# A change to a kernel

A Trainium2 kernel in Tile for eight cores. Each change is traced through the code before it is run; then its result is given, and at the end why.

## The inputs

From the reference program:

~~~python
D_MODEL = 1024
BATCH = 1
SEQ = 1024
DEPTH = 1
HEAD_DIM = 64
ATTN_HEADS = 8
ATTN_WIDTH = ATTN_HEADS * HEAD_DIM
ROPE_DIM = HEAD_DIM // 4
ROPE_THETA = 500000.0
DILATED_PATTERNS = ((128, 1), (512, 4), (2048, 16))
HG_HEADS = 4
HG_EXPAND = 128
HG_VDIM = 128
HG_KDIM = HG_HEADS * HG_EXPAND
HG_WIDTH = HG_HEADS * HG_VDIM
HG_CHUNK = 64
MIX_WIDTH = ATTN_WIDTH + HG_WIDTH
IN_SIZES = (ATTN_WIDTH, ATTN_WIDTH, ATTN_WIDTH, HG_KDIM, HG_KDIM, HG_WIDTH, HG_WIDTH)
IN_COLS = sum(IN_SIZES)
D_FF = 2816
EPS = 1e-6
NEG_INF = -1e30
kernel_name = 'hymba_longnet_hgrn2_macaron_block'
_drawn_inputs = setup_float32
def setup_float32(seed: int = 0) -> dict:
    key = jax.random.key(0)
    ks = jax.random.split(key, 20)
    f32 = jnp.float32
    def nrm(k, shape, fan_in):
        return jax.random.normal(k, shape, f32) * (fan_in ** -0.5)
    def gain(k, shape):
        return 1.0 + 0.02 * jax.random.normal(k, shape, f32)
    return {
        'x': jax.random.normal(ks[0], (BATCH, SEQ, D_MODEL), f32),
        'ffn1_norm': gain(ks[1], (DEPTH, D_MODEL)),
        'ffn1_w1': nrm(ks[2], (DEPTH, D_MODEL, D_FF), D_MODEL),
        'ffn1_w3': nrm(ks[3], (DEPTH, D_MODEL, D_FF), D_MODEL),
        'ffn1_w2': nrm(ks[4], (DEPTH, D_FF, D_MODEL), D_FF),
        'mix_norm': gain(ks[5], (DEPTH, D_MODEL)),
        'w_in': nrm(ks[6], (DEPTH, D_MODEL, IN_COLS), D_MODEL),
        'q_norm': gain(ks[7], (DEPTH, HEAD_DIM)),
        'k_norm': gain(ks[8], (DEPTH, HEAD_DIM)),
        'hg_lb_logits': 0.1 * jax.random.normal(ks[9], (DEPTH + 1, HG_KDIM), f32),
        'hg_out_norm': gain(ks[10], (DEPTH, HG_VDIM)),
        'w_out': nrm(ks[11], (DEPTH, MIX_WIDTH, D_MODEL), MIX_WIDTH),
        'ffn2_norm': gain(ks[12], (DEPTH, D_MODEL)),
        'ffn2_w1': nrm(ks[13], (DEPTH, D_MODEL, D_FF), D_MODEL),
        'ffn2_w3': nrm(ks[14], (DEPTH, D_MODEL, D_FF), D_MODEL),
        'ffn2_w2': nrm(ks[15], (DEPTH, D_FF, D_MODEL), D_FF),
    }
def setup_float32(seed=0):
    import zlib
    import numpy as np
    out = dict(_drawn_inputs(seed))
    spreads = {}
    factors = {'ffn1_norm': 5.018,
     'mix_norm': 3.17,
     'q_norm': 8.0,
     'k_norm': 8.0,
     'hg_out_norm': 6.46,
     'ffn2_norm': 7.812}
    for name, (base, spread) in spreads.items():
        noise = np.random.default_rng([zlib.crc32(name.encode()), seed]).standard_normal(out[name].shape)
        drawn = base * np.exp(spread * noise) if base else spread * noise
        out[name] = __import__('jax').numpy.asarray(drawn.astype(out[name].dtype))
    for name, factor in factors.items():
        out[name] = (out[name] * factor).astype(out[name].dtype)
    return out
def setup_inputs():
    return {k: jnp.asarray(v).astype(jnp.bfloat16) for k, v in setup_float32(0).items()}
~~~

## The kernel

This version passes the check below.

~~~python
import math
import ml_dtypes
import numpy as np
import concourse.bass as bass
import concourse.tile as tile
from concourse import mybir
from concourse.libnrt import PhysicalAddress, get_dma_mask_from_physical
from concourse.replica_groups import logical_to_physical_core_id
BF = mybir.dt.bfloat16
F32 = mybir.dt.float32
ALU = mybir.AluOpType
ACTF = mybir.ActivationFunctionType
GROUP = [list(range(8))]
EPS = 1e-6
S = 1024
D = 1024
FL = 1408
NJ = FL // 128
def input_shard_spec():
    return {
        "ffn1_w1": (None, None, "hbm"),
        "ffn1_w3": (None, None, "hbm"),
        "ffn1_w2": (None, "hbm", None),
        "ffn2_w1": (None, None, "hbm"),
        "ffn2_w3": (None, None, "hbm"),
        "ffn2_w2": (None, "hbm", None),
    }
def _constants():
    bf = ml_dtypes.bfloat16
    c = {}
    blk = np.kron(np.eye(2), np.ones((64, 64)))
    rot = np.zeros((128, 128), np.float32)
    for b in (0, 64):
        for i in range(8):
            rot[b + i + 8, b + i] = -1.0
            rot[b + i, b + i + 8] = 1.0
    s_, t_ = np.meshgrid(np.arange(128), np.arange(128), indexing="ij")
    mask = (s_ // 64 == t_ // 64) & (s_ <= t_)
    c["pack"] = np.concatenate([blk, rot, mask], axis=1).astype(bf)
    inv = np.float32(500000.0) ** (-np.arange(0, 16, 2, dtype=np.float32) / np.float32(16))
    ang = np.arange(S, dtype=np.float32)[None, :] * inv[:, None].astype(np.float32)
    c["rope"] = np.concatenate([np.concatenate([f(ang)] * 2) for f in (np.cos, np.sin)], axis=1).astype(np.float32)
    d = np.arange(128)[:, None] - (np.arange(S)[None, :] - 896)
    cnt = (
        ((d >= 0) & (d <= 128)).astype(np.float64)
        + ((d >= 0) & (d <= 512) & (d % 4 == 0))
        + ((d >= 0) & (d % 16 == 0))
    )
    c["logc"] = np.where(cnt > 0, np.log(np.maximum(cnt, 1)), -1e30).astype(np.float32)
    return c
def kernel(tc, ins, outs):
    nc = tc.nc
    out = outs[0]
    con = {k: nc.inline_tensor(v, name="c_" + k) for k, v in _constants().items()}
    with tc.sbuf_pool(name="sb", bufs=1) as sb, tc.sbuf_pool(name="wk", bufs=1) as wk, \
            tc.psum_pool(name="ps", bufs=1) as pp:
        with tc.manual_schedule(engines={mybir.EngineType.SP, mybir.EngineType.Pool}):
            _body(tc, nc, ins, out, con, sb, wk, pp)
def _body(tc, nc, ins, out, con, sb, wk, pp):
    mm, act, dve, pool = nc.tensor.matmul, nc.scalar.activation, nc.vector, nc.gpsimd
    cnt = [0]
    def nm(s):
        cnt[0] += 1
        return f"{s}{cnt[0]}"
    BANKS = {"bk": 3, "n": 2, "mx": 3}
    def psum(shape, tag, dt=F32):
        return pp.tile(shape, dt, name=nm(tag), tag=tag, bufs=BANKS[tag])
    def tmp(shape, dt, tag, bufs=1):
        return wk.tile(shape, dt, name=nm(tag), tag=tag, bufs=bufs)
    w_in = ins["w_in"]
    pid = nc.sync.partition_id()
    par = (pid // 2) * 2 + 1 - pid % 2
    head = pid // 2
    recvY = [sb.tile([128, 512], BF, name=f"recvY{c}") for c in range(2)]
    hA = [wk.tile([128, 8, 512], BF, name=f"hA{c}", tag=f"hA{c}", bufs=1) for c in range(2)]
    mr = [sb.tile([128, 8, 64], BF, name=f"mr{c}") for c in range(2)]
    h2 = [sb.tile([128, 2, 8, 64], BF, name=f"h2{c}") for c in range(2)]
    recvZ = [sb.tile([64, 1024], BF, name=f"recvZ{c}") for c in range(2)]
    PIECES = (((0, 512), (512, 512)), ((0, 512), (512, 256), (768, 256)))
    oAll = [[nc.dram_tensor(f"oAll{c}{o}", [8, 64, w], BF) for o, w in PIECES[c]] for c in range(2)]
    shared = [t[:] for t in recvY + hA + mr] + [t[:, 1] for t in h2] + [t[:] for t in recvZ]
    shared += [o[:, :, :] for c in range(2) for o in oAll[c]]
    nwr = sb.tile([32, 128], BF, name="nwr")
    ident = sb.tile([128, 128], BF, name="ident")
    pack = sb.tile([128, 3, 128], BF, name="pack")
    blk, rotT, mask = (pack[:, i] for i in range(3))
    rope = sb.tile([128, 2, S], F32, name="rope")
    cos, sin = rope[:, 0], rope[:, 1]
    logc = sb.tile([128, S], F32, name="logc")
    onesb = sb.tile([128, 128], BF, name="onesb")
    ones = sb.tile([128, 128], BF, name="ones")
    eps = sb.tile([128, 1], F32, name="eps")
    one1 = sb.tile([128, 1], F32, name="one1")
    nwa = sb.tile([8, 128], BF, name="nwa")
    nc.scalar.dma_start(out=nwa[:], in_=ins["ffn1_norm"][0].rearrange("(k p) -> k p", p=128))
    xo = tmp([128, 2, D], BF, "k4", 2)
    x3 = ins["x"][0].rearrange("(c r) d -> c r d", c=2)
    apid = nc.scalar.partition_id()
    apar = (apid // 2) * 2 + 1 - apid % 2
    nc.sync.dma_start(out=xo[:, 0], in_=x3[:, bass.ds(pid * 64, 64), :])
    nc.scalar.dma_start(out=xo[:, 1], in_=x3[:, bass.ds(apar * 64, 64), :])
    nc.scalar.preload_act_table_set("natural_log_exp_and_others")
    pool.memset(ident[:], 0.0)
    pool.affine_select(out=ident[:], in_=ident[:], compare_op=ALU.not_equal, fill=1.0, base=0,
                       pattern=[[-1, 128]], channel_multiplier=1)
    dve.memset(nwr[:], 0.0)
    dve.memset(ones[:], 1.0)
    dve.memset(onesb[:], 1.0)
    dve.memset(onesb[0:64], 0.0)
    dve.memset(eps[:], EPS)
    dve.memset(one1[:], 1.0)
    ahead = apid // 2
    nc.scalar.dma_start(out=nwr[25:27, :], in_=ins["hg_lb_logits"][:, bass.ds(ahead * 128, 128)])
    for i, n in ((1, "mix_norm"), (2, "ffn2_norm")):
        pool.dma_start(out=nwr[i * 8:(i + 1) * 8, :], in_=ins[n][0].rearrange("(k p) -> k p", p=128))
    pool.dma_start(out=nwr[24:25, 0:64], in_=ins["q_norm"][0:1, :])
    pool.dma_start(out=nwr[24:25, 64:128], in_=ins["k_norm"][0:1, :])
    pool.dma_start(out=nwr[27:28, :], in_=ins["hg_out_norm"][0:1, :])
    pool.dma_start(out=nwr[28:29, 0:64], in_=ins["hg_out_norm"][0:1, 64:128])
    pool.dma_start(out=nwr[28:29, 64:128], in_=ins["hg_out_norm"][0:1, 0:64])
    qT = sb.tile([128, S], BF, name="qT")
    kT = sb.tile([128, S], BF, name="kT")
    va = sb.tile([128, 8, 64], BF, name="va")
    ibd = sb.tile([128, 8, 2, 64], BF, name="ibd")
    itk = sb.tile([128, 8, 64], BF, name="itk")
    stf = [sb.tile([128, 9, 64], F32, name="stf0")] * 2
    pool.memset(ibd[:], 0.0)
    pool.memset(stf[0][:, 0], 0.0)
    pool.memset(rope[:, 0], 1.0)
    pool.memset(rope[:, 1], 0.0)
    ident2 = sb.tile([128, 128], BF, name="ident2")
    CB = ((0, 256), (256, 384), (640, 384), (1024, 384))
    FW = {1: {}, 2: {}}
    def load_up(n, bi):
        o, w = CB[bi]
        for nmw in ("w1", "w3"):
            t = wk.tile([128, 8, w], BF, name=nm(nmw), tag=f"{nmw}b{bi}", bufs=1)
            nc.sync.dma_start(
                out=t[:], in_=ins[f"ffn{n}_{nmw}"][0, :, o:o + w].rearrange("(k p) f -> p k f", p=128))
            for jj in range(w // 128):
                FW[n][nmw, o // 128 + jj] = t[:, :, jj * 128:(jj + 1) * 128]
    def load_down(n):
        w2 = wk.tile([128, NJ, D], BF, name=nm("w2"), tag="w2", bufs=1)
        for d0 in (0, 512):
            nc.sync.dma_start(
                out=w2[:, :, d0:d0 + 512],
                in_=ins[f"ffn{n}_w2"][0, :, d0:d0 + 512].rearrange("(j p) d -> p j d", p=128))
        FW[n]["w2"] = w2
    for bi in range(4):
        load_up(1, bi)
    load_down(1)
    def col_slice(t, lo, base, n):
        nc.sync.dma_start(out=t[:, :, lo:lo + n],
                          in_=w_in[0, :, bass.ds(base, n)].rearrange("(k p) f -> p k f", p=128))
    wqk = sb.tile([128, 8, 128], BF, name="wqk")
    whf = sb.tile([128, 8, 128], BF, name="whf")
    whq = sb.tile([128, 8, 128], BF, name="whq")
    wvi = sb.tile([128, 8, 128], BF, name="wvi")
    tick = sb.tile([1, 8], BF, name="tick")
    col_slice(wqk, 0, pid * 64, 64)
    col_slice(wqk, 64, pid * 64 + 512, 64)
    col_slice(whf, 0, head * 128 + 2048, 128)
    def after(i, ap):
        nc.sync.dma_start(out=tick[:, i:i + 1], in_=ap)
    nw = sb.tile([128, 32], F32, name="nw")
    na = sb.tile([128, 8], F32, name="na")
    xT = sb.tile([128, 8, 128], BF, name="xT")
    xw = tmp([128, 8, 256], BF, "xw")
    sq1 = tmp([128, 8, 256], BF, "k4", 2)
    hx = tmp([128, 8, 256], BF, "hx")
    nap = psum([128, 8], "n", BF)
    nc.tensor.transpose(nap[:], nwa[:], ident[0:8, 0:8])
    dve.tensor_copy(na[:], nap[:])
    for g in range(4):
        tp = psum([128, 2, 256], "bk", BF)
        for kk in range(2):
            for o in range(2):
                k = g * 2 + kk
                nc.tensor.transpose(tp[:, kk, o * 128:(o + 1) * 128], xo[:, o, k * 128:(k + 1) * 128], ident[:])
        for kk in range(2):
            k = g * 2 + kk
            dve.tensor_scalar(xw[:, k], tp[:, kk], na[:, k:k + 1], None, ALU.mult)
        act(sq1[:, g * 2:g * 2 + 2], tp[:], ACTF.Square)
        act(xT[:, g * 2:g * 2 + 2], tp[:, :, 0:128], ACTF.Copy)
    def rstd_from(ss, shape, n, rtag="nf"):
        r = tmp(shape, F32, rtag, 7 if rtag == "f512" else 3)
        act(r[:], ss, ACTF.Ln, scale=1.0 / n, bias=eps[0:shape[0]])
        act(r[:], r[:], ACTF.Exp, scale=-0.5)
        return r
    ssp = psum([128, 256], "n")
    for k in range(8):
        mm(ssp[:], ones[:], sq1[:, k], start=(k == 0), stop=(k == 7))
    r1 = rstd_from(ssp[:], [128, 256], D)
    for g in range(4):
        gs = slice(g * 2, g * 2 + 2)
        dve.tensor_tensor(hx[:, gs], xw[:, gs], r1[:].unsqueeze(1).to_broadcast([128, 2, 256]), ALU.mult)
    def swiglu(h1, h3, dst, shape):
        xc = tmp(shape, F32, "sg", 4)
        e = tmp(shape, F32, "sg", 4)
        dve.tensor_scalar(xc[:], h1, -40.0, None, ALU.max)
        act(e[:], xc[:], ACTF.Exp, scale=-1.0)
        act(e[:], e[:], ACTF.Ln, bias=one1[:])
        act(e[:], e[:], ACTF.Exp, scale=-1.0)
        dve.tensor_tensor(xc[:], xc[:], e[:], ALU.mult)
        dve.tensor_tensor(dst, xc[:], h3, ALU.mult)
    with tc.collective(replica_groups=GROUP, shared_outs=shared, sems=20) as cc:
        sems = list(cc.sems)
        def pair_send(dst, src):
            s_ = sems.pop()
            n = 0
            for arm in tc.SwitchCoreId([mybir.EngineType.Pool], n=128):
                pa = PhysicalAddress.from_phys(logical_to_physical_core_id(arm.logical ^ 1, arm.node_id_4))
                m = get_dma_mask_from_physical(arm.pa.phys, pa.phys)
                n = max(n, bin(m).count("1"))
                cc.remote_dma(dst, src, remote_sem=s_, pid=pa.pnc, routing_id=pa.rid, dma_engine_mask=m)
            cc.wait_inc(s_, n, acquire=[dst])
        def bcast(dst, src, repeat=None, rearrange=None):
            s_ = sems.pop()
            kw = {"repeat": repeat} if repeat else {"rearrange": rearrange}
            inc = cc.remote_dma_broadcast_einops(dst, src, remote_sem=s_, **kw)
            cc.wait_inc(s_, inc, acquire=[dst])
        a1 = tmp([128, NJ, 256], BF, "a")
        a1v = a1[:].rearrange("p j (o c t) -> p j c o t", o=2, c=2)
        xTv = xT[:].rearrange("p k (c t) -> p c k t", c=2)
        hxv = hx[:].rearrange("p k (o c t) -> p k c o t", o=2, c=2)
        def up1(j):
            src = xw if j < 2 else hx
            ph = psum([128, 2, 256], "bk")
            for i, w in enumerate(("w1", "w3")):
                for k in range(8):
                    mm(ph[:, i], FW[1][w, j][:, k], src[:, k], start=(k == 0), stop=(k == 7))
            if j < 2:
                hr = tmp([128, 2, 256], F32, "nf", 3)
                dve.tensor_tensor(hr[:], ph[:], r1[:].unsqueeze(1).to_broadcast([128, 2, 256]), ALU.mult)
                ph = hr
            swiglu(ph[:, 0], ph[:, 1], a1[:, j], [128, 256])
        def up_chunk(n, j0, j1, rhs, dst):
            nj = j1 - j0
            ph = psum([128, nj, 2, 2, 64], "bk")
            for jj in range(nj):
                for i, w in enumerate(("w1", "w3")):
                    for k in range(8):
                        mm(ph[:, jj, i], FW[n][w, j0 + jj][:, k], rhs(k), start=(k == 0), stop=(k == 7))
            swiglu(ph[:, :, 0], ph[:, :, 1], dst, [128, nj, 2, 64])
        for j in range(2):
            up1(j)
        nwp = psum([128, 32], "n", BF)
        nc.tensor.transpose(nwp[:], nwr[:], ident[0:32, 0:32])
        dve.tensor_copy(nw[:], nwp[:])
        qkw = sb.tile([128, 1], F32, name="qkw")
        dve.tensor_scalar(qkw[0:64], nw[0:64, 24:25], 0.125, None, ALU.mult)
        dve.tensor_copy(qkw[64:128], nw[64:128, 24:25])
        lbd = sb.tile([128, 4], F32, name="lbd")
        dve.tensor_tensor(lbd[:, 0:1], nw[:, 26:27], nw[:, 25:26], ALU.subtract)
        dve.tensor_scalar(lbd[:, 0:1], lbd[:, 0:1], 40.0, -40.0, ALU.min, ALU.max)
        act(lbd[:, 1:2], lbd[:, 0:1], ACTF.Exp, scale=-1.0)
        act(lbd[:, 1:2], lbd[:, 1:2], ACTF.Ln, bias=one1[:])
        dve.tensor_tensor(lbd[:, 2:3], lbd[:, 0:1], lbd[:, 1:2], ALU.add)
        lb = sb.tile([128, 1], F32, name="lb")
        lnk = sb.tile([128, 1], F32, name="lnk")
        act(lb[:], lbd[:, 2:3], ACTF.Exp, scale=-1.0)
        dve.tensor_scalar(lnk[:], lbd[:, 1:2], -1.0, None, ALU.mult)
        dve.tensor_scalar(ident2[:], ident[:], 2.0, None, ALU.mult)
        for j in range(2, 8):
            up1(j)
        JA = ((8, 10), (10, 11))
        def up1c(c):
            for j0, j1 in JA:
                up_chunk(1, j0, j1, lambda k: hxv[:, k, c], a1v[:, j0:j1, c])
        x1 = [sb.tile([128, 8, 64], F32, name=f"x1{c}") for c in range(2)]
        ysend = [tmp([128, 8, 64], BF, "b512", 7) for c in range(2)]
        def w2_part(c):
            ys = []
            for g in range(2):
                y = psum([128, 4, 2, 64], "bk")
                for d in range(4):
                    for j in range(NJ):
                        mm(y[:, d], FW[1]["w2"][:, j, (g * 4 + d) * 128:(g * 4 + d + 1) * 128], a1v[:, j, c],
                           start=(j == 0), stop=(j == NJ - 1))
                gs = slice(g * 4, g * 4 + 4)
                act(ysend[c][:, gs], y[:, :, 1], ACTF.Copy)
                dve.scalar_tensor_tensor(x1[c][:, gs], y[:, :, 0], 0.5, xTv[:, c, gs], ALU.mult, ALU.add)
            pair_send(recvY[c][:], ysend[c][:].rearrange("p k t -> p (k t)"))
        def norm_own(src, dst, wcol):
            xw_ = tmp([128, 8, 64], F32, "nf", 3)
            sq = tmp([128, 8, 64], BF, "nb", 4)
            act(sq[:], src, ACTF.Square)
            dve.tensor_tensor(xw_[:], src, nw[:, wcol:wcol + 8].unsqueeze(2).to_broadcast([128, 8, 64]), ALU.mult)
            ss = psum([128, 64], "n")
            for k in range(8):
                mm(ss[:], ones[:], sq[:, k], start=(k == 0), stop=(k == 7))
            r = rstd_from(ss[:], [128, 64], D)
            dve.tensor_tensor(dst, xw_[:], r[:].unsqueeze(1).to_broadcast([128, 8, 64]), ALU.mult)
        hS = [sb.tile([128, 8, 64], BF, name=f"hS{c}") for c in range(2)]
        def mixnorm(c):
            dve.scalar_tensor_tensor(x1[c][:], recvY[c][:].rearrange("p (k t) -> p k t", k=8), 0.5, x1[c][:],
                                     ALU.mult, ALU.add)
            norm_own(x1[c][:], hS[c][:], 8)
            bcast(hA[c][:], hS[c][:].rearrange("p k t -> p (k t)"), repeat="R p f -> S p R f")
        up1c(0)
        w2_part(0)
        after(0, recvY[0][0:1, 0:1])
        col_slice(whq, 0, head * 128 + 1536, 128)
        col_slice(wvi, 0, pid * 64 + 1024, 64)
        col_slice(wvi, 64, pid * 64 + 2560, 64)
        nc.sync.dma_start(out=pack[:], in_=con["pack"].rearrange("p (i m) -> p i m", i=3))
        for b in (0, 64):
            nc.sync.dma_start(out=rope[b:b + 16], in_=con["rope"].rearrange("p (i m) -> p i m", i=2))
        wg = [None, None]
        mixnorm(0)
        up1c(1)
        w2_part(1)
        after(1, recvY[1][0:1, 0:1])
        for i, w in enumerate(("w1", "w3")):
            wg[i] = wk.tile([128, 8, 256], BF, name=f"wg{i}", tag=f"{w}b0", bufs=1)
            nc.sync.dma_start(out=wg[i][:], in_=w_in[0, :, 3072 + 256 * i:3328 + 256 * i].rearrange(
                "(k p) f -> p k f", p=128))
        nc.sync.dma_start(out=logc[:], in_=con["logc"][:, :])
        mixnorm(1)
        after(2, hA[1][0:1, 0, 0:1])
        wo = wk.tile([128, 8, D], BF, name="wo", tag="w2", bufs=1)
        for q in range(2):
            nc.sync.dma_start(out=wo[q * 64:q * 64 + 64],
                              in_=ins["w_out"][0, q * 512:q * 512 + 512, :].rearrange("(r p) d -> p r d", p=64))
        load_up(2, 0)
        gate = [sb.tile([128, 4, 2, 64], BF, name=f"gate{c}") for c in range(2)]
        H = slice(64, 128)
        def gate_part(c):
            pg = psum([128, 4, 64], "n")
            for h in range(4):
                for k in range(8):
                    mm(pg[:, h], wg[h // 2][:, k, (h % 2) * 128:(h % 2 + 1) * 128], hS[c][:, k], start=(k == 0), stop=(k == 7))
            xc = tmp([128, 4, 2, 64], F32, "nf", 3)
            e = tmp([128, 4, 2, 64], F32, "nf", 3)
            for s in range(2):
                dve.tensor_scalar(xc[H, :, s], pg[s * 64:(s + 1) * 64], -40.0, None, ALU.max)
            act(e[H], xc[H], ACTF.Exp, scale=-1.0)
            act(e[H], e[H], ACTF.Ln, bias=one1[H])
            act(e[H], e[H], ACTF.Exp, scale=-1.0)
            for s in range(2):
                hc = nw[H, 28 - s:29 - s]
                dve.scalar_tensor_tensor(gate[c][H, :, s], xc[H, :, s], hc, e[H, :, s], ALU.mult, ALU.mult)
        ms = [sb.tile([128, 8, 64], BF, name=f"ms{c}") for c in range(2)]
        def proj(c, w):
            p = psum([128, 512], "bk")
            hv = hA[c][:].rearrange("p r (k t) -> p k r t", k=8)
            for k in range(8):
                mm(p[:], w[:, k], hv[:, k], start=(k == 0), stop=(k == 7))
            return p
        def qk_post(c, p):
            cs = slice(c * 512, (c + 1) * 512)
            qw = tmp([128, 512], BF, "b512", 7)
            qsq = tmp([128, 512], BF, "b512", 7)
            act(qw[:], p[:], ACTF.Copy, scale=qkw[:])
            act(qsq[:], p[:], ACTF.Square)
            pss = psum([128, 512], "mx")
            mm(pss[:], blk, qsq[:], start=True, stop=True)
            prt = psum([128, 512], "mx")
            mm(prt[:], rotT, qw[:], start=True, stop=True)
            rs = rstd_from(pss[:], [128, 512], 64, "f512")
            t1 = tmp([128, 512], F32, "f512", 7)
            t2 = tmp([128, 512], F32, "f512", 7)
            dve.scalar_tensor_tensor(t1[:], p[:], qkw[:], cos[:, cs], ALU.mult, ALU.mult)
            dve.tensor_tensor(t2[:], prt[:], sin[:, cs], ALU.mult)
            dve.tensor_tensor(t1[:], t1[:], t2[:], ALU.add)
            dve.tensor_tensor(t1[:], t1[:], rs[:], ALU.mult)
            dve.tensor_copy(qT[0:64, cs], t1[0:64])
            dve.tensor_tensor(qT[64:128, cs], t1[0:64], qT[0:64, cs], ALU.subtract)
            dve.tensor_copy(kT[64:128, cs], t1[64:128])
            act(kT[0:64, cs], t1[64:128], ACTF.Copy)
        def vi_post(c, p):
            vi = tmp([128, 512], BF, "b512", 7)
            act(vi[:], p[:], ACTF.Copy)
            tp = psum([128, 4, 128], "mx", BF)
            for i in range(4):
                nc.tensor.transpose(tp[:, i], vi[:, i * 128:(i + 1) * 128], ident[:])
            ks = slice(c * 4, c * 4 + 4)
            dve.tensor_copy(va[:, ks], tp[:, :, 0:64])
            dve.tensor_copy(itk[:, ks], tp[:, :, 64:128])
            act(ibd[0:64, ks, 0], tp[0:64, :, 64:128], ACTF.Copy)
            act(ibd[64:128, ks, 1], tp[64:128, :, 64:128], ACTF.Copy)
        def hg_elem(c, pf, pq):
            xc = tmp([128, 512], F32, "f512", 7)
            l1 = tmp([128, 512], F32, "f512", 7)
            l2 = tmp([128, 512], F32, "f512", 7)
            G = tmp([128, 512], F32, "f512", 7)
            dve.tensor_scalar(xc[:], pf[:], -40.0, None, ALU.max)
            act(l2[:], xc[:], ACTF.Exp, scale=-1.0)
            act(l1[:], l2[:], ACTF.Ln, bias=one1[:])
            act(l2[:], l2[:], ACTF.Ln, scale=lb[:], bias=one1[:])
            for i in range(8):
                s_ = slice(i * 64, (i + 1) * 64)
                dve.tensor_tensor_scan(G[:, s_], l2[:, s_], l1[:, s_], 0.0, ALU.add, ALU.subtract)
            dec = tmp([128, 8], F32, "hdec", 2)
            Gv = G[:].rearrange("p (c t) -> p c t", t=64)
            act(dec[:], Gv[:, :, 63], ACTF.Exp)
            dve.tensor_tensor(l1[:], l1[:], xc[:], ALU.add)
            dve.tensor_tensor(l1[:], l1[:], G[:], ALU.add)
            kin = tmp([128, 512], BF, "b512", 7)
            act(kin[:], l1[:], ACTF.Exp, scale=-1.0, bias=lnk[:])
            act(l2[:], G[:], ACTF.Exp)
            qd = tmp([128, 512], BF, "b512", 7)
            dve.tensor_tensor(qd[:], pq[:], l2[:], ALU.mult)
            kdec = tmp([128, 8, 64], BF, "b512", 7)
            dve.tensor_tensor(kdec[:], kin[:].rearrange("p (c t) -> p c t", t=64),
                              dec[:].unsqueeze(2).to_broadcast([128, 8, 64]), ALU.mult)
            return qd, kin, kdec, dec
        def hg_core(c, qd, kin, kdec, dec):
            pa = psum([128, 4, 128], "mx")
            for i in range(4):
                mm(pa[:, i], kin[:, i * 128:(i + 1) * 128], qd[:, i * 128:(i + 1) * 128], start=True, stop=True)
            am = tmp([128, 4, 128], BF, "b512", 7)
            dve.tensor_tensor(am[:], pa[:], mask.unsqueeze(1).to_broadcast([128, 4, 128]), ALU.mult)
            pk = psum([128, 4, 128], "mx", BF)
            for i in range(4):
                nc.tensor.transpose(pk[:, i], kdec[:, 2 * i:2 * i + 2].rearrange("p c t -> p (c t)"), ident[:])
            kd = tmp([128, 4, 128], BF, "b512", 7)
            act(kd[:], pk[:], ACTF.Copy)
            pst = psum([128, 4, 2, 64], "mx")
            for i in range(4):
                mm(pst[:, i], kd[:, i], ibd[:, c * 4 + i], start=True, stop=True)
            if c:
                dve.tensor_copy(stf[c][:, 0], stf[0][:, 8])
            for n in range(8):
                dve.scalar_tensor_tensor(stf[c][:, n + 1], stf[c][:, n], dec[:, n:n + 1],
                                         pst[:, n // 2, n % 2], ALU.mult, ALU.add)
            pv = tmp([128, 8, 64], BF, "b512", 7)
            dve.tensor_copy(pv[:], stf[c][:, 0:8])
            po = psum([64, 512], "mx")
            with tc.manual_schedule(engines={mybir.EngineType.PE}):
                for i in range(4):
                    mm(po[:, i * 128:(i + 1) * 128], itk[:, c * 4 + i], am[:, i], start=True, stop=False,
                       skip_group_check=True)
                    for n in (2 * i, 2 * i + 1):
                        t = slice(n * 64, n * 64 + 64)
                        mm(po[:, t], pv[:, n], qd[:, t], start=False, stop=True, skip_group_check=True)
            dve.tensor_copy(ms[c][64:128], po[:].rearrange("p (s t) -> p s t", t=64))
        def attn(c, i):
            qt = c * 4 + i
            nk = (qt + 1) * 128
            T = tmp([128, 1024], F32, "k4", 2)
            m = tmp([128, 2], F32, "am", 2)
            lo = 896 - 128 * qt
            for h, n0 in enumerate(range(0, nk, 512)):
                n1 = min(nk, n0 + 512)
                pS = psum([128, 512], "mx")
                mm(pS[:, :n1 - n0], qT[:, qt * 128:(qt + 1) * 128], kT[:, n0:n1], start=True, stop=True)
                dve.tensor_tensor_reduce(T[:, n0:n1], pS[:, :n1 - n0], logc[:, lo + n0:lo + n1], 1.0,
                                         m[:, 0:1] if h else -1e30, ALU.add, ALU.max, accum_out=m[:, h:h + 1])
            m = m[:, 1:2] if nk > 512 else m[:, 0:1]
            dve.tensor_scalar(m, m, -1.0, None, ALU.mult)
            P = tmp([128, 1024], BF, "aP", 2)
            den = tmp([128, 1], F32, "ad", 2)
            act(P[:, :nk], T[:, :nk], ACTF.Exp, bias=m, accum_out=den[:])
            dve.reciprocal(den[:], den[:])
            dg = tmp([128, 128], BF, "adg", 2)
            dve.tensor_scalar(dg[:], ident[:], den[:], None, ALU.mult)
            PT = tmp([128, 8, 128], BF, "aPT", 2)
            for k0 in range(0, qt + 1, 4):
                k1 = min(qt + 1, k0 + 4)
                pt = psum([128, 4, 128], "mx")
                for k in range(k0, k1):
                    mm(pt[:, k - k0], P[:, k * 128:(k + 1) * 128], dg[:], start=True, stop=True)
                dve.tensor_copy(PT[:, k0:k1], pt[:, :k1 - k0])
            po = psum([64, 2, 64], "mx")
            for k in range(qt + 1):
                mm(po[:].rearrange("p s t -> p (s t)"), va[:, k], PT[:, k], start=(k == 0), stop=(k == qt))
            act(ms[c][0:64, 2 * i:2 * i + 2], po[:], ACTF.Copy)
        x2 = x1
        x2bt = tmp([128, 2, 8, 128], BF, "hx")
        x2b = [x2bt[:, c] for c in range(2)]
        for c in range(2):
            pool.memset(x2b[c][:, :, 64:128], 0.0)
        def a2a(c):
            bcast(mr[c][:], ms[c][:], rearrange="R p S f -> S p R f")
        def owner(c):
            rec = mr[c][H].rearrange("p (h s) t -> p h s t", s=2)
            rsq = tmp([128, 4, 2, 64], BF, "nb", 4)
            act(rsq[:], mr[c][:].rearrange("p (h s) t -> p h s t", s=2), ACTF.Square)
            dve.tensor_tensor(rec, rec, gate[c][H], ALU.mult)
            ss = psum([128, 4, 64], "n")
            for s in range(2):
                mm(ss[:], onesb[:], rsq[:, :, s], start=(s == 0), stop=(s == 1))
            rr = rstd_from(ss[:], [128, 4, 64], 128)
            mx = tmp([128, 8, 64], BF, "nb", 4)
            act(mx[0:64], mr[c][0:64], ACTF.Copy)
            dve.tensor_tensor(mx[H].rearrange("p (h s) t -> p h s t", s=2), rec,
                              rr[H].unsqueeze(2).to_broadcast([64, 4, 2, 64]), ALU.mult)
            xw2 = tmp([128, 8, 64], F32, "nf", 3)
            sq = tmp([128, 8, 64], BF, "nb", 4)
            for g in range(2):
                gs = slice(g * 4, g * 4 + 4)
                po = psum([128, 4, 64], "n")
                for d in range(4):
                    for r in range(8):
                        mm(po[:, d], wo[:, r, (g * 4 + d) * 128:(g * 4 + d + 1) * 128], mx[:, r],
                           start=(r == 0), stop=(r == 7))
                dve.tensor_tensor(x2[c][:, gs], po[:], x1[c][:, gs], ALU.add)
                act(sq[:, gs], x2[c][:, gs], ACTF.Square)
                dve.tensor_tensor(xw2[:, gs], x2[c][:, gs],
                                  nw[:, 16 + g * 4:20 + g * 4].unsqueeze(2).to_broadcast([128, 4, 64]), ALU.mult)
            ss = psum([128, 64], "n")
            for k in range(8):
                mm(ss[:], ones[:], sq[:, k], start=(k == 0), stop=(k == 7))
            r = rstd_from(ss[:], [128, 64], D)
            dve.tensor_tensor(h2[c][:, 0], xw2[:], r[:].unsqueeze(1).to_broadcast([128, 8, 64]), ALU.mult)
            pair_send(h2[c][:, 1], h2[c][:, 0])
            pool.tensor_copy(x2b[c][:, :, 0:64], x2[c][:])
        a2t = tmp([128, 2, NJ, 2, 64], BF, "a")
        a2 = [a2t[:, c] for c in range(2)]
        def up2(c):
            for j0 in range(0, NJ, 2):
                j1 = min(NJ, j0 + 2)
                up_chunk(2, j0, j1, lambda k: h2[c][:, :, k], a2[c][:, j0:j1])
        def down2(c, pi):
            o, w = PIECES[c][pi]
            pz = psum([128, w], "bk")
            for d in range(w // 128):
                mm(pz[:, d * 128:(d + 1) * 128], x2b[c][:, o // 128 + d], ident2[:], start=(d == 0), stop=True,
                   skip_group_check=True)
            for j in range(NJ):
                mm(pz[:], a2[c][:, j].rearrange("p o t -> p (o t)"), FW[2]["w2"][:, j, o:o + w],
                   start=False, stop=(j == NJ - 1), skip_group_check=True)
            zs = tmp([128, w], BF, "ob", 3)
            act(zs[64:128], pz[64:128], ACTF.Copy, scale=0.5)
            rz = recvZ[c][:, o:o + w]
            pair_send(rz, zs[64:128])
            ob = tmp([64, w], BF, "ob", 3)
            dve.scalar_tensor_tensor(ob[:], pz[0:64], 0.5, rz, ALU.mult, ALU.add)
            dst = oAll[c][pi]
            bcast(dst[:, :, :], ob[:], repeat="R p f -> S R p f")
            nc.sync.dma_start(
                out=out[0, c * 512:(c + 1) * 512, o:o + w].rearrange("(r p) d -> r p d", p=64), in_=dst[:, :, :])
        def mix(c):
            pqk = proj(c, wqk)
            qk_post(c, pqk)
            pf = proj(c, whf)
            pq = proj(c, whq)
            hg = hg_elem(c, pf, pq)
            pvi = proj(c, wvi)
            vi_post(c, pvi)
            hg_core(c, *hg)
            for i in range(4):
                attn(c, i)
            a2a(c)
        gate_part(0)
        gate_part(1)
        mix(0)
        after(3, mr[0][0:1, 0, 0:1])
        load_up(2, 1)
        load_up(2, 2)
        owner(0)
        after(4, h2[0][0:1, 1, 0, 0:1])
        load_up(2, 3)
        mix(1)
        owner(1)
        load_down(2)
        up2(0)
        up2(1)
        for c in range(2):
            for pi in range(len(PIECES[c])):
                down2(c, pi)
~~~

## The check

Each version is built for the chip and then run in the instruction-level simulator with its race detector on. The run must end, and the outputs must be finite and agree with the reference within bounds. A version can fail by a data race, a semaphore race, a deadlock, NaN or inf, wrong values, a read of memory that it has not written, or a refusal by the build. The simulator fills memory that was never written with NaN and refuses most reads of bytes that still belong to an earlier tile. Tile gives a tile its slot at its first write; tiles of one tag take their slots in the order in which the code first writes them, while other ready work may be reordered; a deadlock over slots is found when the kernel is built. The race detector takes semaphore waits and drains, with what follows from them, as order. Queue order serves between TensorE's matmuls and transposes, except in the row-tile case below; on another engine it does not order a compute instruction's write after an earlier compute instruction's read, whatever the distance. It also counts as data races, when nothing orders them, two engines on one PSUM bank and 32-partition quadrant, reads included; two matmuls from different row tiles of one tiling mode into one bank and quadrant; and two Pool instructions in which different Q7 cores both read or both write the same 16 partitions, the cores being counted from each operand's start partition. A wait on an engine's compute instruction covers its earlier compute instructions. Most reads of SBUF or PSUM bytes last written under another tensor's name are refused, padding included.

## Change 1, to the kernel above

~~~diff
--- before.py
+++ after.py
@@ -54,7 +54,7 @@
     con = {k: nc.inline_tensor(v, name="c_" + k) for k, v in _constants().items()}
     with tc.sbuf_pool(name="sb", bufs=1) as sb, tc.sbuf_pool(name="wk", bufs=1) as wk, \
             tc.psum_pool(name="ps", bufs=1) as pp:
-        with tc.manual_schedule(engines={mybir.EngineType.SP, mybir.EngineType.Pool}):
+        with tc.manual_schedule():
             _body(tc, nc, ins, out, con, sb, wk, pp)
 def _body(tc, nc, ins, out, con, sb, wk, pp):
     mm, act, dve, pool = nc.tensor.matmul, nc.scalar.activation, nc.vector, nc.gpsimd
@@ -62,7 +62,7 @@
     def nm(s):
         cnt[0] += 1
         return f"{s}{cnt[0]}"
-    BANKS = {"bk": 3, "n": 2, "mx": 3}
+    BANKS = {"bk": 3, "n": 1, "mx": 4}
     def psum(shape, tag, dt=F32):
         return pp.tile(shape, dt, name=nm(tag), tag=tag, bufs=BANKS[tag])
     def tmp(shape, dt, tag, bufs=1):
@@ -317,12 +317,6 @@
                 "(k p) f -> p k f", p=128))
         nc.sync.dma_start(out=logc[:], in_=con["logc"][:, :])
         mixnorm(1)
-        after(2, hA[1][0:1, 0, 0:1])
-        wo = wk.tile([128, 8, D], BF, name="wo", tag="w2", bufs=1)
-        for q in range(2):
-            nc.sync.dma_start(out=wo[q * 64:q * 64 + 64],
-                              in_=ins["w_out"][0, q * 512:q * 512 + 512, :].rearrange("(r p) d -> p r d", p=64))
-        load_up(2, 0)
         gate = [sb.tile([128, 4, 2, 64], BF, name=f"gate{c}") for c in range(2)]
         H = slice(64, 128)
         def gate_part(c):
@@ -347,30 +341,40 @@
             for k in range(8):
                 mm(p[:], w[:, k], hv[:, k], start=(k == 0), stop=(k == 7))
             return p
-        def qk_post(c, p):
+        st = [{}, {}]
+        def qk_a(c):
+            d = st[c]
             cs = slice(c * 512, (c + 1) * 512)
-            qw = tmp([128, 512], BF, "b512", 7)
-            qsq = tmp([128, 512], BF, "b512", 7)
-            act(qw[:], p[:], ACTF.Copy, scale=qkw[:])
-            act(qsq[:], p[:], ACTF.Square)
+            p = proj(c, wqk)
+            d["qw"] = tmp([128, 512], BF, "b512", 7)
+            d["qsq"] = tmp([128, 512], BF, "b512", 7)
+            act(d["qw"][:], p[:], ACTF.Copy, scale=qkw[:])
+            act(d["qsq"][:], p[:], ACTF.Square)
+            d["t1"] = tmp([128, 512], F32, "f512", 7)
+            dve.scalar_tensor_tensor(d["t1"][:], p[:], qkw[:], cos[:, cs], ALU.mult, ALU.mult)
+        def qk_b(c):
+            d = st[c]
+            cs = slice(c * 512, (c + 1) * 512)
             pss = psum([128, 512], "mx")
-            mm(pss[:], blk, qsq[:], start=True, stop=True)
+            mm(pss[:], blk, d["qsq"][:], start=True, stop=True)
             prt = psum([128, 512], "mx")
-            mm(prt[:], rotT, qw[:], start=True, stop=True)
+            mm(prt[:], rotT, d["qw"][:], start=True, stop=True)
             rs = rstd_from(pss[:], [128, 512], 64, "f512")
-            t1 = tmp([128, 512], F32, "f512", 7)
+            t1 = d["t1"]
             t2 = tmp([128, 512], F32, "f512", 7)
-            dve.scalar_tensor_tensor(t1[:], p[:], qkw[:], cos[:, cs], ALU.mult, ALU.mult)
             dve.tensor_tensor(t2[:], prt[:], sin[:, cs], ALU.mult)
             dve.tensor_tensor(t1[:], t1[:], t2[:], ALU.add)
             dve.tensor_tensor(t1[:], t1[:], rs[:], ALU.mult)
+            act(kT[0:64, cs], t1[64:128], ACTF.Copy)
             dve.tensor_copy(qT[0:64, cs], t1[0:64])
+            dve.tensor_copy(kT[64:128, cs], t1[64:128])
             dve.tensor_tensor(qT[64:128, cs], t1[0:64], qT[0:64, cs], ALU.subtract)
-            dve.tensor_copy(kT[64:128, cs], t1[64:128])
-            act(kT[0:64, cs], t1[64:128], ACTF.Copy)
-        def vi_post(c, p):
-            vi = tmp([128, 512], BF, "b512", 7)
+        def vi_a(c):
+            p = proj(c, wvi)
+            vi = st[c]["vi"] = tmp([128, 512], BF, "b512", 7)
             act(vi[:], p[:], ACTF.Copy)
+        def vi_b(c):
+            vi = st[c]["vi"]
             tp = psum([128, 4, 128], "mx", BF)
             for i in range(4):
                 nc.tensor.transpose(tp[:, i], vi[:, i * 128:(i + 1) * 128], ident[:])
@@ -379,63 +383,80 @@
             dve.tensor_copy(itk[:, ks], tp[:, :, 64:128])
             act(ibd[0:64, ks, 0], tp[0:64, :, 64:128], ACTF.Copy)
             act(ibd[64:128, ks, 1], tp[64:128, :, 64:128], ACTF.Copy)
-        def hg_elem(c, pf, pq):
+        def hf_a(c):
+            d = st[c]
+            pf = proj(c, whf)
             xc = tmp([128, 512], F32, "f512", 7)
-            l1 = tmp([128, 512], F32, "f512", 7)
-            l2 = tmp([128, 512], F32, "f512", 7)
-            G = tmp([128, 512], F32, "f512", 7)
+            l1 = d["l1"] = tmp([128, 512], F32, "f512", 7)
+            l2 = d["l2"] = tmp([128, 512], F32, "f512", 7)
             dve.tensor_scalar(xc[:], pf[:], -40.0, None, ALU.max)
             act(l2[:], xc[:], ACTF.Exp, scale=-1.0)
             act(l1[:], l2[:], ACTF.Ln, bias=one1[:])
             act(l2[:], l2[:], ACTF.Ln, scale=lb[:], bias=one1[:])
+            pool.tensor_tensor(xc[:], l1[:], xc[:], ALU.add)
+            d["lx"] = xc
+        def hq_a(c):
+            d = st[c]
+            pq = proj(c, whq)
+            d["hq"] = tmp([128, 512], F32, "f512", 7)
+            act(d["hq"][:], pq[:], ACTF.Copy)
+        def hf_b(c):
+            d = st[c]
+            l1, l2, lx = d["l1"], d["l2"], d["lx"]
+            G = tmp([128, 512], F32, "f512", 7)
             for i in range(8):
                 s_ = slice(i * 64, (i + 1) * 64)
                 dve.tensor_tensor_scan(G[:, s_], l2[:, s_], l1[:, s_], 0.0, ALU.add, ALU.subtract)
-            dec = tmp([128, 8], F32, "hdec", 2)
+            dec = d["dec"] = tmp([128, 8], F32, "hdec", 2)
             Gv = G[:].rearrange("p (c t) -> p c t", t=64)
+            act(l2[:], G[:], ACTF.Exp)
             act(dec[:], Gv[:, :, 63], ACTF.Exp)
-            dve.tensor_tensor(l1[:], l1[:], xc[:], ALU.add)
-            dve.tensor_tensor(l1[:], l1[:], G[:], ALU.add)
-            kin = tmp([128, 512], BF, "b512", 7)
-            act(kin[:], l1[:], ACTF.Exp, scale=-1.0, bias=lnk[:])
-            act(l2[:], G[:], ACTF.Exp)
-            qd = tmp([128, 512], BF, "b512", 7)
-            dve.tensor_tensor(qd[:], pq[:], l2[:], ALU.mult)
-            kdec = tmp([128, 8, 64], BF, "b512", 7)
+            dve.tensor_tensor(lx[:], lx[:], G[:], ALU.add)
+            kin = d["kin"] = tmp([128, 512], BF, "b512", 7)
+            act(kin[:], lx[:], ACTF.Exp, scale=-1.0, bias=lnk[:])
+            qd = d["qd"] = tmp([128, 512], BF, "b512", 7)
+            dve.tensor_tensor(qd[:], d["hq"][:], l2[:], ALU.mult)
+            kdec = d["kdec"] = tmp([128, 8, 64], BF, "b512", 7)
             dve.tensor_tensor(kdec[:], kin[:].rearrange("p (c t) -> p c t", t=64),
                               dec[:].unsqueeze(2).to_broadcast([128, 8, 64]), ALU.mult)
-            return qd, kin, kdec, dec
-        def hg_core(c, qd, kin, kdec, dec):
+        def core1(c):
+            d = st[c]
+            kin, qd, kdec = d["kin"], d["qd"], d["kdec"]
             pa = psum([128, 4, 128], "mx")
             for i in range(4):
                 mm(pa[:, i], kin[:, i * 128:(i + 1) * 128], qd[:, i * 128:(i + 1) * 128], start=True, stop=True)
-            am = tmp([128, 4, 128], BF, "b512", 7)
+            am = d["am"] = tmp([128, 4, 128], BF, "b512", 7)
             dve.tensor_tensor(am[:], pa[:], mask.unsqueeze(1).to_broadcast([128, 4, 128]), ALU.mult)
             pk = psum([128, 4, 128], "mx", BF)
             for i in range(4):
                 nc.tensor.transpose(pk[:, i], kdec[:, 2 * i:2 * i + 2].rearrange("p c t -> p (c t)"), ident[:])
-            kd = tmp([128, 4, 128], BF, "b512", 7)
+            kd = d["kd"] = tmp([128, 4, 128], BF, "b512", 7)
             act(kd[:], pk[:], ACTF.Copy)
+        def core2(c):
+            d = st[c]
+            dec = d["dec"]
             pst = psum([128, 4, 2, 64], "mx")
             for i in range(4):
-                mm(pst[:, i], kd[:, i], ibd[:, c * 4 + i], start=True, stop=True)
+                mm(pst[:, i], d["kd"][:, i], ibd[:, c * 4 + i], start=True, stop=True)
             if c:
                 dve.tensor_copy(stf[c][:, 0], stf[0][:, 8])
             for n in range(8):
                 dve.scalar_tensor_tensor(stf[c][:, n + 1], stf[c][:, n], dec[:, n:n + 1],
                                          pst[:, n // 2, n % 2], ALU.mult, ALU.add)
-            pv = tmp([128, 8, 64], BF, "b512", 7)
-            dve.tensor_copy(pv[:], stf[c][:, 0:8])
+            pv = d["pv"] = tmp([128, 8, 64], BF, "b512", 7)
+            act(pv[:], stf[c][:, 0:8], ACTF.Copy)
+        def core3(c):
+            d = st[c]
+            qd, pv = d["qd"], d["pv"]
             po = psum([64, 512], "mx")
-            with tc.manual_schedule(engines={mybir.EngineType.PE}):
-                for i in range(4):
-                    mm(po[:, i * 128:(i + 1) * 128], itk[:, c * 4 + i], am[:, i], start=True, stop=False,
-                       skip_group_check=True)
-                    for n in (2 * i, 2 * i + 1):
-                        t = slice(n * 64, n * 64 + 64)
-                        mm(po[:, t], pv[:, n], qd[:, t], start=False, stop=True, skip_group_check=True)
+            for i in range(4):
+                mm(po[:, i * 128:(i + 1) * 128], itk[:, c * 4 + i], d["am"][:, i], start=True, stop=False,
+                   skip_group_check=True)
+                for n in (2 * i, 2 * i + 1):
+                    t = slice(n * 64, n * 64 + 64)
+                    mm(po[:, t], pv[:, n], qd[:, t], start=False, stop=True, skip_group_check=True)
             dve.tensor_copy(ms[c][64:128], po[:].rearrange("p (s t) -> p s t", t=64))
-        def attn(c, i):
+        def att_s(c, i):
             qt = c * 4 + i
             nk = (qt + 1) * 128
             T = tmp([128, 1024], F32, "k4", 2)
@@ -452,16 +473,29 @@
             P = tmp([128, 1024], BF, "aP", 2)
             den = tmp([128, 1], F32, "ad", 2)
             act(P[:, :nk], T[:, :nk], ACTF.Exp, bias=m, accum_out=den[:])
+            st[c]["P", i] = P, den
+        def att_d(c, i):
+            P, den = st[c]["P", i]
             dve.reciprocal(den[:], den[:])
-            dg = tmp([128, 128], BF, "adg", 2)
+            dg = st[c]["dg", i] = tmp([128, 128], BF, "adg", 2)
             dve.tensor_scalar(dg[:], ident[:], den[:], None, ALU.mult)
-            PT = tmp([128, 8, 128], BF, "aPT", 2)
+        def att_t(c, i):
+            qt = c * 4 + i
+            P, den = st[c]["P", i]
+            dg = st[c]["dg", i]
+            PT = st[c]["PT", i] = tmp([128, 8, 128], BF, "aPT", 2)
             for k0 in range(0, qt + 1, 4):
                 k1 = min(qt + 1, k0 + 4)
                 pt = psum([128, 4, 128], "mx")
                 for k in range(k0, k1):
                     mm(pt[:, k - k0], P[:, k * 128:(k + 1) * 128], dg[:], start=True, stop=True)
-                dve.tensor_copy(PT[:, k0:k1], pt[:, :k1 - k0])
+                if k0:
+                    act(PT[:, k0:k1], pt[:, :k1 - k0], ACTF.Copy)
+                else:
+                    dve.tensor_copy(PT[:, k0:k1], pt[:, :k1 - k0])
+        def att_v(c, i):
+            qt = c * 4 + i
+            PT = st[c]["PT", i]
             po = psum([64, 2, 64], "mx")
             for k in range(qt + 1):
                 mm(po[:].rearrange("p s t -> p (s t)"), va[:, k], PT[:, k], start=(k == 0), stop=(k == qt))
@@ -473,24 +507,28 @@
             pool.memset(x2b[c][:, :, 64:128], 0.0)
         def a2a(c):
             bcast(mr[c][:], ms[c][:], rearrange="R p S f -> S p R f")
-        def owner(c):
+        def own_a(c):
+            d = st[c]
             rec = mr[c][H].rearrange("p (h s) t -> p h s t", s=2)
             rsq = tmp([128, 4, 2, 64], BF, "nb", 4)
             act(rsq[:], mr[c][:].rearrange("p (h s) t -> p h s t", s=2), ACTF.Square)
-            dve.tensor_tensor(rec, rec, gate[c][H], ALU.mult)
+            mg = tmp([128, 4, 2, 64], F32, "nf", 3)
+            dve.tensor_tensor(mg[H], rec, gate[c][H], ALU.mult)
             ss = psum([128, 4, 64], "n")
             for s in range(2):
                 mm(ss[:], onesb[:], rsq[:, :, s], start=(s == 0), stop=(s == 1))
             rr = rstd_from(ss[:], [128, 4, 64], 128)
-            mx = tmp([128, 8, 64], BF, "nb", 4)
+            mx = d["mx"] = tmp([128, 8, 64], BF, "nb", 4)
             act(mx[0:64], mr[c][0:64], ACTF.Copy)
-            dve.tensor_tensor(mx[H].rearrange("p (h s) t -> p h s t", s=2), rec,
+            dve.tensor_tensor(mx[H].rearrange("p (h s) t -> p h s t", s=2), mg[H],
                               rr[H].unsqueeze(2).to_broadcast([64, 4, 2, 64]), ALU.mult)
+        def own_b(c):
+            mx = st[c]["mx"]
             xw2 = tmp([128, 8, 64], F32, "nf", 3)
             sq = tmp([128, 8, 64], BF, "nb", 4)
             for g in range(2):
                 gs = slice(g * 4, g * 4 + 4)
-                po = psum([128, 4, 64], "n")
+                po = psum([128, 4, 64], "mx")
                 for d in range(4):
                     for r in range(8):
                         mm(po[:, d], wo[:, r, (g * 4 + d) * 128:(g * 4 + d + 1) * 128], mx[:, r],
@@ -499,6 +537,9 @@
                 act(sq[:, gs], x2[c][:, gs], ACTF.Square)
                 dve.tensor_tensor(xw2[:, gs], x2[c][:, gs],
                                   nw[:, 16 + g * 4:20 + g * 4].unsqueeze(2).to_broadcast([128, 4, 64]), ALU.mult)
+            st[c]["own"] = xw2, sq
+        def own_c(c):
+            xw2, sq = st[c]["own"]
             ss = psum([128, 64], "n")
             for k in range(8):
                 mm(ss[:], ones[:], sq[:, k], start=(k == 0), stop=(k == 7))
@@ -508,10 +549,9 @@
             pool.tensor_copy(x2b[c][:, :, 0:64], x2[c][:])
         a2t = tmp([128, 2, NJ, 2, 64], BF, "a")
         a2 = [a2t[:, c] for c in range(2)]
-        def up2(c):
-            for j0 in range(0, NJ, 2):
-                j1 = min(NJ, j0 + 2)
-                up_chunk(2, j0, j1, lambda k: h2[c][:, :, k], a2[c][:, j0:j1])
+        def up2(c, u):
+            j0, j1 = 2 * u, min(NJ, 2 * u + 2)
+            up_chunk(2, j0, j1, lambda k: h2[c][:, :, k], a2[c][:, j0:j1])
         def down2(c, pi):
             o, w = PIECES[c][pi]
             pz = psum([128, w], "bk")
@@ -525,38 +565,102 @@
             act(zs[64:128], pz[64:128], ACTF.Copy, scale=0.5)
             rz = recvZ[c][:, o:o + w]
             pair_send(rz, zs[64:128])
+            st[c]["pz", pi] = pz, rz
+        def down2_fin(c, pi):
+            o, w = PIECES[c][pi]
+            pz, rz = st[c]["pz", pi]
             ob = tmp([64, w], BF, "ob", 3)
             dve.scalar_tensor_tensor(ob[:], pz[0:64], 0.5, rz, ALU.mult, ALU.add)
             dst = oAll[c][pi]
             bcast(dst[:, :, :], ob[:], repeat="R p f -> S R p f")
             nc.sync.dma_start(
                 out=out[0, c * 512:(c + 1) * 512, o:o + w].rearrange("(r p) d -> r p d", p=64), in_=dst[:, :, :])
-        def mix(c):
-            pqk = proj(c, wqk)
-            qk_post(c, pqk)
-            pf = proj(c, whf)
-            pq = proj(c, whq)
-            hg = hg_elem(c, pf, pq)
-            pvi = proj(c, wvi)
-            vi_post(c, pvi)
-            hg_core(c, *hg)
-            for i in range(4):
-                attn(c, i)
-            a2a(c)
         gate_part(0)
+        qk_a(0)
+        mixnorm(1)
+        hf_a(0)
+        qk_b(0)
+        hq_a(0)
         gate_part(1)
-        mix(0)
+        hf_b(0)
+        vi_a(0)
+        after(2, hA[1][0:1, 0, 0:1])
+        wo = wk.tile([128, 8, D], BF, name="wo", tag="w2", bufs=1)
+        for q in range(2):
+            nc.sync.dma_start(out=wo[q * 64:q * 64 + 64],
+                              in_=ins["w_out"][0, q * 512:q * 512 + 512, :].rearrange("(r p) d -> p r d", p=64))
+        load_up(2, 0)
+        att_s(0, 0)
+        att_s(0, 1)
+        qk_a(1)
+        vi_b(0)
+        core1(0)
+        att_d(0, 0)
+        hf_a(1)
+        att_t(0, 0)
+        core2(0)
+        qk_b(1)
+        att_d(0, 1)
+        att_t(0, 1)
+        att_s(0, 2)
+        hq_a(1)
+        att_v(0, 0)
+        att_v(0, 1)
+        att_s(0, 3)
+        att_d(0, 2)
+        core3(0)
+        vi_a(1)
+        att_t(0, 2)
+        att_d(0, 3)
+        att_t(0, 3)
+        att_v(0, 2)
+        att_v(0, 3)
+        a2a(0)
         after(3, mr[0][0:1, 0, 0:1])
         load_up(2, 1)
         load_up(2, 2)
-        owner(0)
+        hf_b(1)
+        att_s(1, 0)
+        vi_b(1)
+        core1(1)
+        att_d(1, 0)
+        att_t(1, 0)
+        own_a(0)
+        core2(1)
+        att_s(1, 1)
+        own_b(0)
+        att_v(1, 0)
+        att_d(1, 1)
+        att_t(1, 1)
+        core3(1)
+        own_c(0)
         after(4, h2[0][0:1, 1, 0, 0:1])
         load_up(2, 3)
-        mix(1)
-        owner(1)
+        att_s(1, 2)
+        att_v(1, 1)
+        att_d(1, 2)
+        att_t(1, 2)
+        att_s(1, 3)
+        up2(0, 0)
+        att_v(1, 2)
+        att_d(1, 3)
+        att_t(1, 3)
+        up2(0, 1)
+        att_v(1, 3)
+        a2a(1)
+        up2(0, 2)
+        own_a(1)
+        up2(0, 3)
+        own_b(1)
         load_down(2)
-        up2(0)
-        up2(1)
-        for c in range(2):
-            for pi in range(len(PIECES[c])):
-                down2(c, pi)
+        up2(0, 4)
+        own_c(1)
+        up2(0, 5)
+        for u in range(6):
+            up2(1, u)
+        todo = [(c, pi) for c in range(2) for pi in range(len(PIECES[c]))]
+        for n, (c, pi) in enumerate(todo):
+            down2(c, pi)
+            if n:
+                down2_fin(*todo[n - 1])
+        down2_fin(*todo[-1])
~~~

### Trace

1. Hunks in order.
 - `manual_schedule()` drops its engine set, so PE, ACT and DVE also appear to run in written order.
 - `BANKS` becomes bk 3, n 1, mx 4.
 - In the setup section, `after(2, ...)`, the `wo` load and `load_up(2, 0)` are removed below a context line `mixnorm(1)`.
 - `qk_post`, `vi_post`, `hg_elem`, `hg_core` and `attn` are split into stages sharing a dict `st`. `hq` (tag f512) is new, one add moves to Pool, and some copies move to ACT.
 - `owner` splits in three, with new `mg` (tag nf) and `po` moved from n to mx.
 - `up2` takes a unit index, and `down2` is split from `down2_fin`.
 - The tail becomes an interleaved list that contains `mixnorm(1)`, the moved `after(2)`, `wo` and `load_up(2, 0)`.

2. PSUM total: 3+1+4 = 8 banks, each tile at most 2 KiB per partition, which is the eight-bank size. Can a one-bank "n" block? Its users in order are `nap`, `ssp`, `nwp`, the `ss` of `norm_own`, `pg`, the `ss` of `own_a` and the `ss` of `own_c`. Each is consumed by the ACT or DVE lines of the same function before the next is written. The old `po` of `owner` now sits in "mx". No two "n" tiles need to live together.

3. "mx" with four banks: `qk_b` holds `pss` and `prt`, the most in any stage. `core1`, `core2`, `core3`, `att_*` and `own_b` evacuate inside their own stage. "bk": `down2(n)` runs before `down2_fin(n-1)`, so two `pz` live at once, of three. That closes.

4. With all engines in written order, it is enough that a slot is freed by a read written earlier. Tag b512 (7):
 - `qk_a(0)` makes 2, and `qk_b(0)` frees them.
 - `hf_b(0)` makes `kin`, `qd`, `kdec`; `vi_a(0)` makes 4; `qk_a(1)` makes 6; `vi_b(0)` leaves 5.
 - `core1(0)` adds `am` (6). After `kin` has had its last read, `kd` brings the count to 6. `kdec` then goes, leaving 5.
 - `core2(0)` adds `pv` (6), and `kd` goes. `qk_b(1)` leaves `qd`, `am`, `pv`. `core3(0)` ends them.
 - `vi_a(1)` and `hf_b(1)` reach 4, and the later stages stay below 7.
 Slots come from a free pool, so `pv` need not take the slot of the live `qd`.

5. Tag f512 (7): `t1` 1, `hf_a(0)` 4, `qk_b(0)` 6, back to 3, `hq` 4, `G` 5, then 0. The c=1 round repeats this. Tag nf (3): `own_a` holds `mg` and `rr`; `own_b` and `own_c` hold `xw2` and a new `r`. The peak is 2.

6. Attention tags (2 each): `att_s(0,2)` comes after `att_t(0,0)` and `att_t(0,1)`, so both P slots are free. `att_t(0,2)` comes after `att_v(0,0)` and `att_v(0,1)`, so PT is free. For c=1, `att_v(1,0)` precedes `att_t(1,1)`, and `att_v(1,1)` precedes `att_t(1,2)`. For dg, `att_d(0,2)` follows `att_t(0,0)` and `att_t(0,1)`. No cycle appears.

7. Weight slots: `wo` takes "w2" after `w2_part(1)`. `load_down(2)` is written after `own_b(1)`, the last reader of `wo`. `load_up(2, 0)` replaces `wg`, and both `gate_part` calls now stand before it. The first `FW[2]` reads, in `up2(0, 0)`, follow all four `load_up` calls; `w2` is first read in `down2`.

8. New operands: `pool.tensor_tensor(xc[:], l1[:], xc[:], ALU.add)` has only SBUF operands, so the PSUM ban of the Trainium skill's GPSIMD page is not touched. Input and output share the same partitions, 0 to 127. Is `lx` the same value as before? It is l1+xc, then `dve.tensor_tensor(lx[:], lx[:], G[:], ALU.add)`, the old sum. `mg[H]`, `rec` and `gate[c][H]` all start at partition 64, one quadrant, so no held-instruction hang pair arises. `act(l2[:], G[:], ACTF.Exp)` comes after the scans that read `l2`.

9. `up2(c, u)`: u=0 gives (0,2), u=3 gives (6,8), u=5 gives (10,11). All eleven are covered for both c. `core3` keeps its PE order because the outer schedule now covers PE.

10. Now `mixnorm(1)`. In the third hunk the line carries no minus sign: it stays after the `logc` load. The tail adds `+        mixnorm(1)` after `qk_a(0)`. So it runs twice for c=1. Does a second run merely repeat? Its first line is `dve.scalar_tensor_tensor(x1[c][:], recvY[c][:]..., 0.5, x1[c][:], ALU.mult, ALU.add)`, an accumulation in place. After the first call, x1[1] = x + 0.5·y_own + 0.5·y_recv. After the second, it is x + 0.5·y_own + 1.0·y_recv. Nothing between resets `x1[1]`: only `w2_part(1)` writes it plainly, earlier, and `recvY[1]` still holds its data.

11. Does that survive to the output? `norm_own` then rewrites `hS[1]` from the wrong x1, and `bcast` sends it to `hA[1]`, which `qk_a(1)`, `hf_a(1)` and the rest read. `gate_part(1)` reads the second `hS[1]`. `x2 = x1` carries the extra half of the partner's share into the residual and the second FFN. The extra term is large: `ffn1_norm` is scaled by 5.018, so the SwiGLU outputs are far above unit size, and half of them is no rounding matter. Half of all rows, 512 to 1023, are affected.

12. Does something stop the run sooner? Semaphores are `sems=20`. Sends: `recvY` 2, `hA` 2 plus the extra 1, `mr` 2, `h2` 2, and five pieces with two each, 10. The sum is 19, so `sems.pop()` never meets an empty list.

13. The second broadcast writes the same `hA[1]` bytes on the peers. Is it ordered after the first? On the sender, the second write of `hS[1]` must follow the first broadcast's read of it, a dependency that Tile tracks, and Pool waits for the first broadcast's arrivals on its own core. No local compute reader touches `hA[1]` between the two; `after(2, ...)` and `qk_a(1)` come after the second. Whether the sender's tracked completion covers the landing at each peer, and whether a second send into an acquired buffer is accepted, lies in the collective's code, which is left out. A race or a refusal is therefore possible but not shown.

14. Weighing: slots, banks, orders and operands close. The certain fault on every schedule is the doubled accumulation into `x1[1]`, which stays finite because norms and clamps bound what follows. A remote write race on `hA[1]` ranks second, as only possible. The forecast is finite but wrong values in the second half of the rows.

Verdict before the run: it gives wrong values (chance of passing: 3 in 100).

### Result

The version failed with a data race.

~~~text
concourse.bass_interp.WorkerRaceCondition: Worker process crashed during simulation: 2 (exit code 1), 3 (exit code 1), 4 (exit code 1), 5 (exit code 1), 6 (exit code 1), 7 (exit code 1), 8 (exit code 1)
Worker 2 raised bass_rust.RaceCondition: Multi-core race on hA1_110: prior op issued by core 0, current op issued by core 0 (detected on core 1)
WRITE(hA1_110) without proper synchronization with prior op WRITE(hA1_110) that updates collective_16_88 to 4, but this WRITE only waited on collective_16_88 >= 0.
Prior Instruction I-1113 :  PL RemoteDMABroadcastHostgenTriggerAnt wait:S[DVE_88]>=75 out=[dt.bfloat16@hA1_110_set:[[4096, 128], [1, 4096]]] in=[dt.bfloat16@hS1_481_set:[[512, 128], [1, 512]]] contiguous_bytes=1024 remote_sem=117 remote_sem_name=collective_16_88 local_sem_update=SyncUpdate(sync_type='semaphore', id=141, ant_name='DMAHOSTGEN0_88', update_mode='sem-add-imm', update_value=16, update_reg=None) src_stride_d=0 src_stride_i=262144 src_stride_j=0 dst_stride_s=1024 dst_stride_i=262144 dst_stride_j=0 dim_i=128 dim_j=1 dst_shared=False cce=0 cce_dtype=0 replica_group_size=8 port_peer_onl [cut]
Current Instruction I-1198 :  PL RemoteDMABroadcastHostgenTriggerAnt wait:S[DVE_88]>=83 out=[dt.bfloat16@hA1_110_set:[[4096, 128], [1, 4096]]] in=[dt.bfloat16@hS1_481_set:[[512, 128], [1, 512]]] contiguous_bytes=1024 remote_sem=116 remote_sem_name=collective_15_88 local_sem_update=SyncUpdate(sync_type='semaphore', id=142, ant_name='DMAHOSTGEN1_88', update_mode='sem-add-imm', update_value=16, update_reg=None) src_stride_d=0 src_stride_i=262144 src_stride_j=0 dst_stride_s=1024 dst_stride_i=262144 dst_stride_j=0 dim_i=128 dim_j=1 dst_shared=False cce=0 cce_dtype=0 replica_group_size=8 port_peer_o [cut]
Prior Instruction Traceback:
File "kernel.py", line 58, in kernel
_body(tc, nc, ins, out, con, sb, wk, pp)
File "kernel.py", line 319, in _body
mixnorm(1)
File "kernel.py", line 299, in mixnorm
bcast(hA[c][:], hS[c][:].rearrange("p k 
~~~

## Trying a fix

Step 10 found the repeated `mixnorm(1)`, and step 13 its second broadcast. Prior I-1113 (line 319, `collective_16_88` to 4) and current I-1198 (other traceback cut) both write `hA1_110`, the latter waiting for >= 0. The tail's interleaved call is intended; the stale setup call must go.

~~~diff
--- before.py
+++ after.py
@@ -317,5 +317,4 @@
                 "(k p) f -> p k f", p=128))
         nc.sync.dma_start(out=logc[:], in_=con["logc"][:, :])
-        mixnorm(1)
         gate = [sb.tile([128, 4, 2, 64], BF, name=f"gate{c}") for c in range(2)]
         H = slice(64, 128)
~~~

One call leaves one write of `hA[1]` and one addition into `x1[1]`. It precedes `gate_part(1)`, `after(2, ...)` and `qk_a(1)`, the first readers of its results. Sends fall from 19 to 18 of 20 slots. The `n` bank still passes from `gate_part(0)` to `mixnorm(1)` to `gate_part(1)`, and `nf` stays within three. The remaining risk is a fault in the long interleaved tail that this early race hid; the slot counts make that unlikely. Chance of passing: 87 in 100.

The patched version passed the check.

The run confirms that one call of `mixnorm(1)` clears the race and that no fault hid behind it; the patched version was not run on a chip. The patch cures the fault, since the second push is gone and no order is added. The interleaving stays whole, and the printed code shows no other doubled push. What the doubled add into `x1[1]` would have done to the values was never tested, because the race stopped that run first.

## Why change 1 failed

`cc.wait_inc` only declares a count, a rule settled from the tools' source, and its `acquire=[dst]` binds the declaring core's own later accesses. The count declared here is of arrivals at that core, and it does not show what landed on a peer. Before the change each `hA[c]` was pushed once, so no second push needed order.

No run on a chip is shown, so what the race would do there stays open; if a first push landed last, `hA[1]` would keep bytes of the older `hS[1]`.

The trace in hindsight. Steps 10 and 11 found the duplicated call and the in-place add, which is real and would likely give wrong values (not run). Step 13 asked the right question, whether the second broadcast is ordered after the first at the peers, but then said "Pool waits for the first broadcast's arrivals on its own core" and set the rest aside as lying in code left out. `cc.wait_inc(s_, inc, acquire=[dst])` itself holds no engine; its `acquire=[dst]` binds the core's own later accesses, here the second broadcast on Pool. Even that wait for this count does not show that the core's own data had landed on another core. With that rule the printed code was enough: two `bcast` calls into one `hA[1]`, two slots from `sems.pop()`, and no peer's reply between them.

Step 14 then ranked the race as "only possible" behind the wrong values. The detector stops in mid-run, while values are compared only at the end, so the race was the failure to forecast. The count of 19 sends in step 12 is right.

To carry over. When a diff moves a call that pushes into peers' buffers, check that the old call is gone, and for any bytes pushed twice look for an order from the first landing at the receiver to the second push, such as a signal or a later push back, direct or through another core, that the sender waits for; `acquire=` on the sender's own semaphore does not give one by itself.
